# A change to a kernel

A Trainium2 kernel in raw Bass for eight cores. Each change is traced through the code before it is run; then its result is given, and at the end why.

## The inputs

From the reference program:

~~~python
D_MODEL = 1024
BATCH = 8
SEQ = 4096
DEPTH = 1
MEM_TOKENS = 256
RMS_EPS = 1e-5
D_MIX = D_MODEL
HEAD_DIM = 64
ATTN_WIDTH = D_MIX // 2
N_Q_HEADS = ATTN_WIDTH // HEAD_DIM
N_KV_HEADS = 2
Q_PER_KV = N_Q_HEADS // N_KV_HEADS
WINDOW = 128
ATTN_BLOCK = 128
ROT_DIM = HEAD_DIM // 4
ROPE_THETA = 500000.0
MAX_POS_OFFSET = 2048
SSD_WIDTH = D_MIX - ATTN_WIDTH
SSD_HEAD_DIM = 64
SSD_HEADS = SSD_WIDTH // SSD_HEAD_DIM
SSD_GROUPS = 2
SSD_HEADS_PER_GROUP = SSD_HEADS // SSD_GROUPS
SSD_STATE = 128
SSD_CONV = 4
SSD_CHUNK = 128
SSD_CONV_DIM = SSD_WIDTH + 2 * SSD_GROUPS * SSD_STATE
DT_MIN = 0.001
DT_MAX = 0.1
SPLIT_POINTS = (
    ATTN_WIDTH,
    ATTN_WIDTH + N_KV_HEADS * HEAD_DIM,
    ATTN_WIDTH + 2 * N_KV_HEADS * HEAD_DIM,
    ATTN_WIDTH + 2 * N_KV_HEADS * HEAD_DIM + SSD_WIDTH,
    ATTN_WIDTH + 2 * N_KV_HEADS * HEAD_DIM + SSD_WIDTH + SSD_CONV_DIM,
)
IN_PROJ_DIM = SPLIT_POINTS[-1] + SSD_HEADS
XATTN_HEADS = 4
XATTN_HEAD_DIM = 128
N_GROUPS = 4
~~~

The reference program's inputs, by name, type and shape, before any split over the cores:

~~~text
x: float32 [8, 4096, 1024]
mem: float32 [8, 256, 1024]
positions: int32 [8, 4096]
mix_norm_w: float32 [1, 1024]
w_in: float32 [1, 1024, 2312]
attn_sinks: float32 [1, 8]
ssd_conv_w: float32 [1, 4, 1024]
ssd_conv_b: float32 [1, 1024]
ssd_dt_bias: float32 [1, 8]
ssd_a_log: float32 [1, 8]
ssd_d: float32 [1, 8]
attn_out_norm_w: float32 [1, 512]
ssd_out_norm_w: float32 [1, 512]
w_out: float32 [1, 1024, 1024]
xattn_norm_w: float32 [1, 1024]
mem_norm_w: float32 [1, 1024]
xattn_w_q: float32 [1, 1024, 512]
xattn_w_kv: float32 [1, 1024, 1024]
xattn_w_o: float32 [1, 512, 1024]
ffn_norm_w: float32 [1, 1024]
router_group_w: float32 [1, 1024, 4]
router_group_b: float32 [1, 4]
router_expert_w: float32 [1, 1024, 32]
router_expert_b: float32 [1, 32]
expert_w_gate: float32 [1, 32, 1024, 256]
expert_w_up: float32 [1, 32, 1024, 256]
expert_w_down: float32 [1, 32, 256, 1024]
final_norm_w: float32 [1024]
~~~

## The kernel

This version passes the check below. Parts that the changes do not touch are left out, as marked.

~~~python
import numpy as np
import concourse.bass as bass
import concourse.mybir as mybir
from concourse.bass_utils import run_bass_kernel_spmd
F32 = mybir.dt.float32
BF16 = mybir.dt.bfloat16
I32 = mybir.dt.int32
AF = mybir.ActivationFunctionType
ALU = mybir.AluOpType
PI = float(np.pi)
D = 1024
NCORES = 8
SEQ = 4096
MEMT = 256
C_MIXW, C_XAW, C_MEMW, C_FFNW, C_CONVB, C_CONVW, C_INVF, C_MXN, NCOL = 0, 8, 16, 24, 32, 40, 72, 73, 81
R_SINK, R_DTB, R_ALOG, R_DSK, R_RB, R_FNW, NROW = 0, 8, 16, 24, 32, 68, 1092
REG = 4224
NT = 95
NRING = 11
OOB = 1 << 20
CASTP = 8.0
EPSC = 32.0 * float(np.sqrt(1e-5))
NXG, NXT = 4, 2
I_E, I_EM, I_G, I_GM, I_OFF, I_TOK2, I_TRI, I_TOK, I_K, NIOT = 0, 32, 64, 68, 72, 104, 136, 264, 296, 328
JORD = ((6, 7, 8, 9, 0, 4, 1), (4, 5, 0, 1, 2, 3), (2, 3, 5, 10, 11, 12, 13))
class Sched:
    def __init__(self, nc):
# ... lines 28 to 32 left out
        for e in self.eng:
            self.sem[e] = nc.alloc_semaphore("s_" + e)
# ... lines 35 to 48 left out
    def _model(self, e, reads, writes, dur, dma=False, occ=0.1, nb=0):
# ... lines 50 to 56 left out
        if dma:
            self.dfree = max(self.dfree, t) + nb / 190e3
            fin = max(fin, self.dfree + 2.0)
        self.efree[e] = t + occ if dma else fin
        if e == "pe":
            fin += 0.15
# ... lines 63 to 68 left out
    def _need(self, e, ev):
# ... lines 70 to 75 left out
        for k2, v2 in self.vc.get((k, v), {}).items():
            if self.waited[e].get(k2, 0) < v2:
                self.waited[e][k2] = v2
        s = self.sem[k] if k in self.sem else self.dsem[k]
        if self.defer is not None:
            self.defer[k] = (s, v)
        else:
            self.eng[e].wait_ge(s, v)
    def _deps(self, e, reads, writes):
        for b in list(reads) + list(writes):
            self._need(e, self.last_w.get(b))
        for b in list(writes) + [r for r in reads if isinstance(r, str) and r.startswith("ps")]:
            for ev in self.readers.get(b, ()):
                if b in writes or ev[0] != e:
                    self._need(e, ev)
    def _record(self, ev, reads, writes):
        for b in writes:
            self.last_w[b] = ev
            self.readers[b] = []
        for b in reads:
            d = dict(self.readers.get(b, []))
            d[ev[0]] = max(d.get(ev[0], 0), ev[1])
            self.readers[b] = list(d.items())
    def start_of(self, it):
# ... lines 100 to 102 left out
        elif kind == "dma":
            e, reads, writes, nb = a[0], a[4], a[5], it[2].get("not_before", 0.0)
        elif kind == "idma":
            e, reads, writes, nb = "pool", a[2], a[3], 0.0
        else:
            return 0.0
        t = max(self.efree[e], nb)
# ... lines 110 to 114 left out
    def emit(self, items):
        self.collect = None
        for (kind, a, kw) in items:
            if kind == "op":
                self.op(*a)
            elif kind == "dma":
                kw = dict(kw)
                nb = kw.pop("not_before", None)
                self.dma(*a, **kw)
            elif kind == "idma":
                self.idma(*a)
            else:
                a[0](*a[1])
    def op(self, e, fn, reads=(), writes=(), cost=0.5):
# ... lines 129 to 134 left out
        waits = list(self.defer.values())
# ... lines 136 to 150 left out
    def dma(self, q, out, in_, key, reads=(), writes=(), **kw):
        if self.collect is not None:
            self.collect.append(("dma", (q, out, in_, key, reads, writes), kw))
            return
        nb = 1
        for d_ in out.shape:
            nb *= int(d_)
        nb *= 2 if out.dtype == BF16 else 4
        self._model(q, reads, writes, 2.0 + nb / 150e3, dma=True, occ=(0.65 if q == "pool" else 0.4),
                    nb=nb * (1.5 if q == "pool" else 1.0))
        dk = ("d", key)
        if dk not in self.dsem:
            self.dsem[dk] = self.nc.alloc_semaphore("d_%d" % len(self.dsem))
            self.dcnt[dk] = 0
        self._deps(q, reads, writes)
        ins = self.eng[q].dma_start(out=out, in_=in_, **kw)
        self.dcnt[dk] += 16
        ins.then_inc(self.dsem[dk], 16)
        self.vc[(dk, self.dcnt[dk])] = dict(self.waited[q])
        self._record((dk, self.dcnt[dk]), reads, writes)
    def idma(self, fn, key, reads=(), writes=()):
        if self.collect is not None:
            self.collect.append(("idma", (fn, key, reads, writes), {}))
            return
        self._model("pool", reads, writes, 4.0, dma=True, occ=1.2)
        dk = ("d", key)
        if dk not in self.dsem:
            self.dsem[dk] = self.nc.alloc_semaphore("d_%d" % len(self.dsem))
            self.dcnt[dk] = 0
        self._deps("pool", reads, writes)
        ins = fn(self.eng["pool"])
        self.dcnt[dk] += 16
        ins.then_inc(self.dsem[dk], 16)
        self.vc[(dk, self.dcnt[dk])] = dict(self.waited["pool"])
        self._record((dk, self.dcnt[dk]), reads, writes)
    def fence(self, keys):
        for e in self.eng:
            for b in keys:
                self._need(e, self.last_w.get(b))
                for ev in self.readers.get(b, ()):
                    self._need(e, ev)
    def finish(self, q="sp"):
        for e in self.eng:
            if self.cnt[e] > 0:
                self._need(q, (e, self.cnt[e]))
        for dk, v in self.dcnt.items():
            if v > 0:
                self._need(q, (dk, v))
class Arena:
    def view(self, off, shape, dtype):
        save = self.off
        self.off = off
        a = self.alloc(shape, dtype)
        self.off = save
        return a
    def __init__(self, nc, nbytes):
        self.base = (nc.sbuf_base + 31) // 32 * 32
        self.t = nc.alloc_sbuf_tensor("arena", [128, nbytes // 4], F32)
        self.cap = nbytes
        self.off = 0
    def alloc(self, shape, dtype):
        esz = 2 if dtype == BF16 else 4
        n = int(np.prod(shape))
        nb = (n * esz + 31) // 32 * 32
# ... lines 215 to 225 left out
def build(T, stop=99):
    class _Stop(Exception):
        pass
    def chk(stage):
        if stop <= stage:
            raise _Stop()
    try:
        return _build(T, chk)
    except _Stop:
        pass
    return _NC[0]
_NC = [None]
def _build(T, chk):
    assert T % 512 == 0
    NCH = T // 128
    NST = T // 512
    TP = min(T, 2048)
    NPASS = T // TP
    NPC = TP // 128
    nc = bass.Bass("TRN2", target_bir_lowering=False)
    def din(name, shape, dt=F32):
        return nc.dram_tensor(name, list(shape), dt, kind="ExternalInput").ap()
# ... lines 248 to 265 left out
    out_d = nc.dram_tensor("out", [T, D], F32, kind="ExternalOutput").ap()
    x2_d = nc.dram_tensor("x2scr", [T, D], F32).ap()
    xn_d = nc.dram_tensor("xnscr", [T, D], BF16).ap()
    wb_d = nc.dram_tensor("wbscr", [32 * 128, 6144], BF16).ap()
    tg_d = nc.dram_tensor("trigtab", [4, 8, T], F32).ap()
    sl_d = nc.dram_tensor("slots", [33 * REG, 2], I32).ap()
    _NC[0] = nc
    S = Sched(nc)
    A = Arena(nc, 207 * 1024)
    _chk = chk
    def chk(stage):
        try:
            _chk(stage)
        except Exception:
            S.finish("sp")
            raise
    pst = nc.alloc_psum_tensor("pst", [128, 4096], F32)
    ps_i = [0]
    ps_busy = [False] * 8
    def PS():
        for _ in range(8):
            i = ps_i[0]
            ps_i[0] = (i + 1) % 8
            if not ps_busy[i]:
                return pst[:, i * 512:(i + 1) * 512], "ps%d" % i
        raise RuntimeError("no free PSUM bank")
    def PSa(n=1):
        while True:
            free = [(ps_i[0] + d) % 8 for d in range(8) if not ps_busy[(ps_i[0] + d) % 8]]
            if len(free) >= n:
                take = free[:n]
                for i in take:
                    ps_busy[i] = True
                ps_i[0] = (take[-1] + 1) % 8
                return [(pst[:, i * 512:(i + 1) * 512], "ps%d" % i) for i in take]
            yield
    def PSr(*keys):
        if S.collect is not None:
            S.collect.append(("call", (PSr, keys), {}))
            return
        for k in keys:
            ps_busy[int(k[2:])] = False
    def fsz(ap):
        n = 1
        for d in ap.shape[1:]:
            n *= int(d)
        return n
    def ecost(eng, out):
        n = fsz(out)
        if eng == "act":
            return 0.2 + n / 1250.0
        if eng == "pool":
            return 0.25 + n / 560.0
        return 0.12 + n / 900.0
    tset = {AF.Exp: 0, AF.Ln: 1, AF.Silu: 2, AF.Sin: 2}
    tcur = [0]
    def act(out, in_, func, R, W, **kw):
        c = ecost("act", out)
        if func in tset and tset[func] != tcur[0]:
            tcur[0] = tset[func]
            c += 1.3
        S.op("act", lambda e: e.activation(out=out, in_=in_, func=func, **kw), R, W, cost=c)
    def tt(eng, out, in0, in1, op, R, W):
        S.op(eng, lambda e: e.tensor_tensor(out=out, in0=in0, in1=in1, op=op), R, W, cost=ecost(eng, out))
    def ts(eng, out, in0, s1, s2, op0, op1, R, W):
        if op1 is None:
            S.op(eng, lambda e: e.tensor_scalar(out=out, in0=in0, scalar1=s1, scalar2=None, op0=op0), R, W,
                 cost=ecost(eng, out))
        else:
            S.op(eng, lambda e: e.tensor_scalar(out=out, in0=in0, scalar1=s1, scalar2=s2, op0=op0, op1=op1), R, W,
                 cost=ecost(eng, out))
    def stt(eng, out, in0, sc, in1, op0, op1, R, W):
        S.op(eng, lambda e: e.scalar_tensor_tensor(out=out, in0=in0, scalar=sc, in1=in1, op0=op0, op1=op1), R, W,
             cost=ecost(eng, out))
    def cp(eng, out, in_, R, W):
        if eng == "act":
            S.op(eng, lambda e: e.activation(out=out, in_=in_, func=AF.Copy), R, W, cost=ecost(eng, out))
        else:
            S.op(eng, lambda e: e.tensor_copy(out=out, in_=in_), R, W, cost=ecost(eng, out))
    def mm(lst, R, W):
        def f(e):
            first = None
            for (o, l, r, st, sp) in lst:
                i = e.matmul(o, lhsT=l, rhs=r, start=st, stop=sp)
                first = first or i
            return (first, i)
        c = sum(max(0.2, fsz(r) / 860.0) if l.dtype == F32 else max(0.09, fsz(r) / 1900.0)
                      for (o, l, r, st, sp) in lst)
        S.op("pe", f, R, W, cost=c)
    def tr(lst, idn, R, W):
        def f(e):
            first = None
            for (o, i_) in lst:
                i = e.transpose(out=o, in_=i_, identity=idn)
                first = first or i
            return (first, i)
        S.op("pe", f, R, W, cost=len(lst) * (0.3 if idn.dtype == F32 else 0.1))
    def recip(out, in_, R, W):
        S.op("dve", lambda e: e.reciprocal(out=out, in_=in_), R, W)
    def memset(eng, ap, v, W):
        S.op(eng, lambda e: e.memset(ap, v), (), W)
# ... lines 367 to 394 left out
    def rstd_chain(ss, rstd, inv_n, kss, krs):
        act(rstd, ss, AF.Ln, [kss, "epsc"], [krs], scale=inv_n, bias=epsc)
        act(rstd, rstd, AF.Exp, [krs], [krs], scale=-0.5)
# ... lines 398 to 401 left out
    def fold(W, src, st, kst, k, sc):
        n_ = fsz(W)
        S.dma("sp", st[:, 0:n_], src, "fold" + kst[0], writes=kst)
        if len(W.shape) == 2:
            ts("dve", W, st[:, 0:n_], sc, None, ALU.mult, None, kst + ["cols"], [k])
        else:
            tt("dve", W, st[:, 0:n_].rearrange("p (a b) -> p a b", a=8), sc, ALU.mult, kst + ["cols"], [k])
    def fold_gen(f):
        xv = xacts[1].rearrange("p a b -> p (a b)").bitcast(F32)
        mixw = cols[:, C_MIXW:C_MIXW + 8].unsqueeze(2)
        NFS = 5
# ... lines 413 to 443 left out
    COS = A.alloc([512], F32)
    SIN = A.alloc([512], F32)
# ... lines 446 to 468 left out
    MT = A.alloc([8, 128], BF16)
# ... lines 470 to 506 left out
    KWKV, KMEMX, KMEMN, KMEMT = ["Wo"], ["y1", "y2_0"], ["MT"], ["segc0", "segc1"]
# ... lines 508 to 548 left out
    for q_ in range(2):
        memset("pool", Vhs[q_][:, :, :, 64:65], 1.0, ["Vh%d_%d" % (q_, c) for c in range(5)])
        memset("pool", kThs[q_], 0.0, ["kTh%d" % q_])
    def XT(s_):
        return ["xT%d_%d" % (s_ % 2, j) for j in range(4)]
    def run_streams(gens):
        live = list(gens)
        order = {id(g_): i_ for i_, g_ in enumerate(live)}
        pend = {}
        idle = 0
        while live or pend:
            moved = False
            for g_ in list(live):
                if id(g_) in pend:
                    continue
                S.collect = []
                try:
                    next(g_)
                except StopIteration:
                    live.remove(g_)
                got, S.collect = S.collect, None
                if got:
                    pend[id(g_)] = got
                    moved = True
            if pend:
                best = min(pend, key=lambda k: (round(S.start_of(pend[k][0]), 2), order[k]))
                S.emit(pend.pop(best))
                moved = True
            idle = 0 if moved else idle + 1
            assert idle < 10000, "stream scheduler stuck"
        assert not any(ps_busy), "PSUM bank leaked by a stream"
    def rstd_g(ss, rstd, inv_n, kss, krs):
        act(rstd, ss, AF.Ln, [kss, "epsc"], [krs], scale=inv_n, bias=epsc)
        yield
        act(rstd, rstd, AF.Exp, [krs], [krs], scale=-0.5)
        yield
    def rstd_p(ss, rstd, kss, krs):
        n_ = fsz(ss)
        ts("pool", rstd, ss, 1e-5, None, ALU.add, None, [kss], [krs])
        yield
        tt("pool", rstd, rstd, nhalf[:, 0:n_], ALU.pow, [krs, "nhalf"], [krs])
        yield
    def a1_gen(s_, j0):
        xt_ = xT[s_ % 2]
        yield from wait(("rope", s_ - 2), ("conv", s_ - 2, 0), ("conv", s_ - 2, 1), ("a3", s_ - 2))
        for j in (j0, j0 + 2):
            n = s_ * 4 + j
            xs_, kx = xl0[j] if s_ == 0 else (xin[j0], "xin%d" % j0)
            kss, krs, kxn = "a1ss%d" % j0, "a1rs%d" % j0, "xn%d" % j0
            ssc = smA[:, j0 * 2:j0 * 2 + 1]
# ... lines 599 to 616 left out
    FL = {}
    def wait(*ks):
        while not all(FL.get(k) for k in ks):
            yield
    NCT = T // 16
    tgS = [t_[:, 0:NCT] for t_ in (rt1, rt2, attn, mixT.rearrange("p a b -> p (a b)").bitcast(F32))]
    def trig_all():
        KT = ["rt1", "rt2", "attn", "mixT"]
# ... lines 625 to 630 left out
        for (rows_, shift) in (((0, 1), PI / 2), ((2, 3), 0.0)):
# ... lines 632 to 643 left out
            for k in rows_:
                ov = mix[k // 2].bitcast(F32)[:, (k % 2) * 256:(k % 2) * 256 + NCT]
                ko = "mix%s%d" % ("AB"[k % 2], k // 2)
                act(ov, tga, AF.Sin, [KT[1]], [ko], scale=(-1.0 if k == 2 else 1.0))
                yield
                S.dma("sp", tg_d[k].rearrange("f (b c) -> (f b) c", b=16), ov, "tgw%d" % k, reads=[ko],
# ... lines 650 to 652 left out
    def trig_gen(s_):
        yield from wait(("rope", s_ - 1), "trigall")
        for (tab, ktab, k0) in ((COS, "COS", 0), (SIN, "SIN", 2)):
            for h in range(2):
                S.dma("sp", tab[h * 64:h * 64 + 16, :],
                      tg_d[k0:k0 + 2, :, s_ * 512:(s_ + 1) * 512].rearrange("k f c -> (k f) c"), ktab,
                      reads=["tg%d" % k0, "tg%d" % (k0 + 1)], writes=[ktab])
        yield
        FL[("trig", s_)] = True
    def proj_fm(s_, c, pb, kb):
        xt_ = xT[s_ % 2]
        mm([(pb, Wf[:, c, kc, :], xt_[:, kc, :], kc == 0, kc == 7) for kc in range(8)],
           ["Wf%d" % c] + XT(s_), [kb])
        return pb, kb
    def rope_gen(s_):
        q_ = s_ % 2
# ... lines 669 to 693 left out
    def conv_gen(s_, par):
        yield from wait(("ssd", s_ - 2), *[("a1", s_, j) for j in range(4)])
        for c in range(par, 8, 2):
            hb = c // 4
            yield from wait(("silu", s_, 0) if hb else ("silu", s_ - 1, 1), ("wf", 6 + c))
            (pa, ka), = yield from PSa(1)
            proj_fm(s_, 6 + c, pa, ka)
# ... lines 701 to 720 left out
    def silu_gen(s_):
        q_ = s_ % 2
# ... lines 723 to 725 left out
        for hb in range(2):
# ... lines 727 to 733 left out
            for c in range(hb * 4, hb * 4 + 4):
                act(xact[:, c, :], cacc[c % 4], AF.Silu, ["cacc%d" % (c % 4), "cols"], ["xact%d_%d" % (q_, c)],
                    bias=cols[:, C_CONVB + c:C_CONVB + c + 1])
            for i, j in enumerate((2 * hb, 2 * hb + 1)):
                act(zs[j], pz[i][0], AF.Silu, [pz[i][1]], ["zs%d_%d" % (q_, j)])
                PSr(pz[i][1])
            yield
            FL[("silu", s_, hb)] = True
        FL[("conv", s_, 0)] = FL[("conv", s_, 1)] = True
    def a3_gen(s_):
        q_ = s_ % 2
# ... lines 745 to 751 left out
        for j in range(4):
# ... lines 753 to 756 left out
            yield
            cp("dve", Vh[:, 1 + j, :, 0:64], p2[:, 0:128].rearrange("p (g d) -> p g d", g=2), [k2], ["Vh%d_%d" % (q_, 1 + j)])
            yield
            tt("dve", dtt[:, j, :], p2[:, 128:136], rows[:, R_DTB:R_DTB + 8], ALU.add, [k2, "rows"], [kdt])
# ... lines 761 to 779 left out
    def swa_gen(s_):
        q_ = s_ % 2
# ... lines 782 to 785 left out
        for j in range(4):
            n = s_ * 4 + j
            tok = slice(j * 128, (j + 1) * 128)
            blocks = [0, 1] if n > 0 else [1]
            for g in range(2):
                pS = yield from PSa(2)
# ... lines 792 to 809 left out
                for i in range(4):
                    for b in blocks:
                        o_ = b * 256 + (i // 2) * 128
                        lst.append((pO[:, i * 65:(i + 1) * 65], Pb[i % 2][:, o_:o_ + 128], Vh[:, j + b, g, :],
                                    b == blocks[0], b == blocks[-1]))
                mm(lst, ["P0", "P1", "Vh%d_%d" % (q_, j), "Vh%d_%d" % (q_, j + 1)], [kO])
                yield
                pOv = pO[:, 0:260].rearrange("p (i d) -> p i d", i=4)
# ... lines 818 to 833 left out
    def ssdF_gen(s_):
# ... lines 835 to 837 left out
        XACT = ["xact%d_%d" % (p_, c) for c in range(8)]
# ... lines 839 to 895 left out
    def ssdT_gen(s_):
        p_ = s_ % 2
        xact, zs = xacts[p_], zss[p_]
        XACT = ["xact%d_%d" % (p_, c) for c in range(8)]
        for j in range(4):
# ... lines 901 to 908 left out
            mm([(pyo[:, g * 256:(g + 1) * 256], xact[:, 6 + g, tok],
                 Sbf[:, g * 4:(g + 1) * 4, :].rearrange("p h d -> p (h d)"), True, True) for g in range(2)],
               XACT + ["Sbf"], [kyo])
            yield
            mm([(pst_[:, g * 256:(g + 1) * 256], xsB_[:, 512 + g * 128:512 + (g + 1) * 128],
                 xdte_[:, g * 4:(g + 1) * 4, :].rearrange("p h d -> p (h d)"), True, True) for g in range(2)],
               [kxs, kxd], [kst])
            yield
            tt("dve", Sst, Sst, ed[:, 1, j, :].unsqueeze(2).to_broadcast([128, 8, 64]), ALU.mult, ["Sst", kec], ["Sst"])
            yield
            tt("dve", Sst, Sst, pst_.rearrange("p (h d) -> p h d", h=8), ALU.add, ["Sst", kst], ["Sst"])
            PSr(kst)
            yield
            cp("act", Sbf, Sst, ["Sst"], ["Sbf"])
            yield
            tt("dve", y1, pyo.rearrange("p (h d) -> p h d", h=8), ed[:, 0, j, :].unsqueeze(2).to_broadcast([128, 8, 64]),
               ALU.mult, [kyo, kec], ["y1"])
            PSr(kyo)
            yield
            tt("dve", y1, y1, y2s[q_], ALU.add, ["y1", "y2_%d" % q_], ["y1"])
            yield
            y1f = y1.rearrange("p h d -> p (h d)")
            tt("pool", y1f, y1f, zs[j], ALU.mult, ["y1", "zs%d_%d" % (p_, j)], ["y1"])
            yield
            for g in range(2):
                act(junk[:, 0:256], y1f[:, g * 256:(g + 1) * 256], AF.Square, ["y1"], ["junk", "sdss"], scale=1.0 / 16,
                    accum_out=smA[:, 12 + g:13 + g])
                yield
            yield from rstd_p(smA[:, 12:14], smA[:, 14:16], "sdss", "sdrs")
            yield from wait(("op", n - 2))
            for g in range(2):
                ts("dve", mix[j % 2][:, 512 + g * 256:512 + (g + 1) * 256], y1f[:, g * 256:(g + 1) * 256],
                   smA[:, 14 + g:15 + g], None, ALU.mult, None, ["y1", "sdrs"], ["mixB%d" % (j % 2)])
                yield
            FL[("ssd_c", n)] = True
            FL[("ssdT", n)] = True
        FL[("ssd", s_)] = True
    def op_gen(s_):
        for j in range(4):
            n = s_ * 4 + j
            kx = "xrs%d" % (n % 2)
            xr = xrs[n % 2]
            S.dma("sp", xr, x_d[n * 128:(n + 1) * 128, :], kx, writes=[kx])
            yield
            yield from wait(("swa_c", n), ("ssd_c", n))
            (pb, kb), = yield from PSa(1)
            pbb = pb.bitcast(BF16)
            mx_ = mix[j % 2]
            tr([(pbb[:, c * 128:(c + 1) * 128], mx_[:, c * 128:(c + 1) * 128]) for c in range(8)], identb,
               ["mixA%d" % (j % 2), "mixB%d" % (j % 2), "identb"], [kb])
            yield
            FL[("op", n)] = True
            cp("act", mixT.rearrange("p c t -> p (c t)"), pbb, [kb], ["mixT"])
            PSr(kb)
            yield
            for hf in range(2):
                (po, ko), = yield from PSa(1)
                mm([(po, mixT[:, kc, :], Wo[:, kc, hf * 512:(hf + 1) * 512], kc == 0, kc == 7) for kc in range(8)],
                   ["mixT", "Wo"], [ko])
                yield
                tt("dve", xr[:, hf * 512:(hf + 1) * 512], po, xr[:, hf * 512:(hf + 1) * 512], ALU.add,
                   [ko, kx], [kx])
                PSr(ko)
                yield
            S.dma("sp", x2_d[n * 128:(n + 1) * 128, :], xr, kx, reads=[kx], writes=["x2d%d" % n])
            yield
    def cast_gen():
        yield from wait(("rope", 0))
        t_ = max(S.efree.values())
        for e_ in range(32):
            for q_ in range(3):
                cs = slice(q_ * 2048, (q_ + 1) * 2048)
                S.dma("pool", wb_d[e_ * 128:(e_ + 1) * 128, cs], we_d[e_ * 128:(e_ + 1) * 128, cs],
                      "wb%d" % e_, writes=["wb%d" % e_], not_before=t_)
                t_ += CASTP
                yield
    for k_ in ("swa", "ssd", "op", "ssdT", "rope"):
        FL[(k_, -1)] = True
        FL[(k_, -2)] = True
    for (tab, ktab, v_) in ((COS, "COS", 1.0), (SIN, "SIN", 0.0)):
        memset("pool", tab, v_, [ktab])
    for k_ in (("silu", -1, 1), ("conv", -1, 0), ("conv", -1, 1), ("conv", -2, 0), ("conv", -2, 1), ("a3", -1), ("a3", -2)):
        FL[k_] = True
    def chain(f, *a):
        for s_ in range(NST):
            yield from f(s_, *a)
    def wo_gen():
        yield from wait("memkv")
        for kc in range(8):
            fold(Wo[:, kc, :], wo_d[kc * 128:(kc + 1) * 128, :], xrs[kc % 2], ["xrs%d" % (kc % 2)], "Wo",
                 cols[:, C_MXN + kc:C_MXN + kc + 1])
            yield
        FL["wo"] = True
    def ops_gen():
        yield from wait("wo")
        yield from chain(op_gen)
    def mem_gen():
        yield from wait("wkv")
        yield from memkv_gen()
        FL["memkv"] = True
    run_streams([trig_all(), ops_gen(), chain(ssdT_gen), chain(ssdF_gen), chain(swa_gen), cast_gen(), chain(a3_gen), chain(rope_gen),
                 chain(conv_gen, 0), chain(conv_gen, 1), chain(silu_gen), chain(a1_gen, 0), chain(a1_gen, 1),
                 fold_gen(0), fold_gen(1), fold_gen(2), fold_gen(3), fold_gen(4), post_gen(), wo_gen(), mem_gen(), chain(trig_gen)])
    chk(9)
    A_keys = list(S.last_w.keys())
    A.off = mark0
    S.fence(A_keys)
    WR_off = A.off
    WR = A.alloc([NRING, 6144], BF16)
    endring = A.off
    iot = A.alloc([NIOT], F32)
    trisb = A.alloc([128], BF16)
    onesb = A.alloc([128], BF16)
    posf4 = [A.alloc([4], F32) for _ in range(2)]
    fl4 = A.alloc([4], F32)
    cumf = A.alloc([32], F32)
    cumb = A.alloc([32], BF16)
    smB = A.alloc([32], F32)
    rstdm = A.alloc([NCH], F32)
    markM = A.off
    NPRE = 5
    A.off = mark0 + NPRE * 12288
    fnr = A.alloc([1024], F32)
    yacc = A.alloc([8, 1024], F32)
    Wxq = A.alloc([8, 512], BF16)
    Wxo = A.alloc([4, 1024], BF16)
    Wr32 = A.alloc([8, 36], F32)
    x2nT = A.alloc([8, 512], BF16)
    assert A.off <= endring
    A.off = markM
    x2n = [A.alloc([1024], BF16) for _ in range(2)]
    x3n = [A.alloc([1024], BF16) for _ in range(2)]
    qxT = A.alloc([4, 512], BF16)
    PxT = [A.alloc([512], BF16) for _ in range(4)]
    oTs = [A.alloc([4, 512], BF16) for _ in range(2)]
    rden = [A.alloc([512], F32) for _ in range(2)]
    x3T32 = A.alloc([8, 512], F32)
    lgT = A.alloc([512], F32)
    lg4 = A.alloc([4, 36], F32)
    rs = A.alloc([4, 12], F32)
    r44 = [A.alloc([4, 4], F32) for _ in range(4)]
    r432 = [A.alloc([4, 32], F32) for _ in range(5)]
    ohsb = A.alloc([4, 32], BF16)
    posi = A.alloc([8], I32)
    prt = A.alloc([8, 2], I32)
    prtf = prt.rearrange("p a b -> p (a b)").bitcast(F32).rearrange("p (a b) -> p a b", b=2)
    S.dma("sp", x3T32, xq_d.rearrange("(c p) n -> p c n", p=128), "Wxq", writes=["x3T"])
    S.dma("pool", Wxo, xo_d.rearrange("(c p) n -> p c n", p=128), "Wxo", writes=["Wxo"])
    S.dma("sp", iot, iot_d, "iot", writes=["iot"])
    S.dma("sp", fnr, fnr_d, "fnr", writes=["fnr"])
    S.dma("sp", Wr32, wr_d.rearrange("(c p) n -> p c n", p=128), "Wr32", writes=["Wr32"])
    for q_ in range(4):
        tt("dve", Wxq[:, 2 * q_:2 * q_ + 2, :], x3T32[:, 2 * q_:2 * q_ + 2, :],
           cols[:, C_XAW + 2 * q_:C_XAW + 2 * q_ + 2].unsqueeze(2).to_broadcast([128, 2, 512]), ALU.mult,
           ["x3T", "cols"], ["Wxq"])
    tt("dve", Wr32, Wr32, cols[:, C_FFNW:C_FFNW + 8].unsqueeze(2).to_broadcast([128, 8, 36]), ALU.mult,
       ["Wr32", "cols"], ["Wr32"])
    cp("dve", trisb, iot[:, I_TRI:I_TRI + 128], ["iot"], ["trisb"])
    cp("dve", onesb, ones, ["ones"], ["onesb"])
    memset("dve", cumf, 0.0, ["cumf"])
    memset("dve", cumb, 0.0, ["cumb"])
    NSTP = NCH // 4
    def load_w(e_, sl):
        S.dma("sp", WR[:, sl, :], wb_d[e_ * 128:(e_ + 1) * 128, :], "Wp%d" % e_, reads=["wb%d" % e_], writes=["Wp%d" % e_])
    FB = {}
    def waitb(*ks):
        while not all(FB.get(k) for k in ks):
            yield
    def la_gen(par):
        ssc, rsc = smB[:, par * 2:par * 2 + 1], smB[:, par * 2 + 1:par * 2 + 2]
        kss, krs, kxn = "lass%d" % par, "lars%d" % par, "x2n%d" % par
        for s_ in range(NSTP):
            yield from waitb(("xo", s_ - 2, 0), ("xo", s_ - 2, 1))
            for j in (par, par + 2):
                ci = s_ * 4 + j
                ky = "y%d" % (ci % 8)
                ya = yacc[:, ci % 8, :]
                S.dma("sp", ya, x2_d[ci * 128:(ci + 1) * 128, :], ky, reads=["x2d%d" % ci], writes=[ky])
                yield
                act(junk, ya, AF.Square, [ky], ["junk", kss], accum_out=ssc)
                yield
                yield from rstd_g(ssc, rsc, 1.0 / D, kss, krs)
                act(x2n[par], ya, AF.Copy, [ky, krs], [kxn], scale=rsc)
                yield
                yield from waitb(("qx", s_ - 1))
                (pb, kb), = yield from PSa(1)
                pbb = pb.bitcast(BF16)
                tr([(pbb[:, c * 128:(c + 1) * 128], x2n[par][:, c * 128:(c + 1) * 128]) for c in range(8)], identb,
                   [kxn, "identb"], [kb])
                yield
                cp("dve", x2nT[:, :, j * 128:(j + 1) * 128], pbb.rearrange("p (c t) -> p c t", c=8), [kb], ["x2nT%d" % j])
                PSr(kb)
                yield
            FB[("la", s_, par)] = True
    X2 = ["x2nT%d" % j for j in range(4)]
    def xa_gen():
        for s_ in range(NSTP):
            yield from waitb(("la", s_, 0), ("la", s_, 1))
            for h in range(4):
                (pb, kb), = yield from PSa(1)
                mm([(pb, Wxq[:, kc, h * 128:(h + 1) * 128], x2nT[:, kc, :], kc == 0, kc == 7) for kc in range(8)],
                   ["Wxq"] + X2, [kb])
                yield
                act(qxT[:, h, :], pb, AF.Copy, [kb], ["qxT"])
                PSr(kb)
                yield
            FB[("qx", s_)] = True
            yield from waitb(("xo", s_ - 2, 0), ("xo", s_ - 2, 1))
            oT = oTs[s_ % 2]
            for h in range(4):
                px = [PxT[(h % 2) * 2 + m] for m in range(2)]
                kpx = ["PxT%d" % ((h % 2) * 2 + m) for m in range(2)]
                for m in range(2):
                    (pb, kb), = yield from PSa(1)
                    mm([(pb, KmT[:, h, m * 128:(m + 1) * 128], qxT[:, h, :], True, True)], ["KmT", "qxT"], [kb])
                    yield
                    act(px[m], pb, AF.Exp, [kb], [kpx[m]], scale=float(128 ** -0.5))
                    PSr(kb)
                    yield
                (pD, kD), (pO, kO) = yield from PSa(2)
                mm([(pD, onesb, px[m], m == 0, m == 1) for m in range(2)], kpx + ["onesb"], [kD])
                yield
                mm([(pO, Vm[:, m, h, 0:128], px[m], m == 0, m == 1) for m in range(2)], kpx + ["Vm"], [kO])
                yield
                recip(rden[h % 2], pD, [kD], ["rden%d" % (h % 2)])
                PSr(kD)
                yield
                tt("dve", oT[:, h, :], pO, rden[h % 2], ALU.mult, [kO, "rden%d" % (h % 2)], ["oT%d_%d" % (s_ % 2, h)])
                PSr(kO)
                yield
            FB[("xa", s_)] = True
    def xo_gen(par):
        ssc = smB[:, 12 + par:13 + par]
        kss = "xoss%d" % par
        for s_ in range(NSTP):
            yield from waitb(("xa", s_), ("rt", s_ - 2))
            oT = oTs[s_ % 2]
            KOT = ["oT%d_%d" % (s_ % 2, h) for h in range(4)]
            for j in (par, par + 2):
                ci = s_ * 4 + j
                ky = "y%d" % (ci % 8)
                ya = yacc[:, ci % 8, :]
                kx3 = "x3n%d" % par
                for hf in range(2):
                    (po, ko), = yield from PSa(1)
                    mm([(po, oT[:, kc, j * 128:(j + 1) * 128], Wxo[:, kc, hf * 512:(hf + 1) * 512], kc == 0, kc == 3)
                        for kc in range(4)], KOT + ["Wxo"], [ko])
                    yield
                    tt("dve", ya[:, hf * 512:(hf + 1) * 512], po, ya[:, hf * 512:(hf + 1) * 512], ALU.add,
                       [ko, ky], [ky])
                    PSr(ko)
                    yield
                S.dma("sp", out_d[ci * 128:(ci + 1) * 128, :], ya, "x3s%d" % (ci % 8), reads=[ky], writes=["x3d%d" % ci])
                act(junk, ya, AF.Square, [ky], ["junk", kss], accum_out=ssc)
                yield
                krm = "rstdm%d" % ci
                yield from rstd_g(ssc, rstdm[:, ci:ci + 1], 1.0 / D, kss, krm)
                stt("dve", x3n[par], ya, rstdm[:, ci:ci + 1], fnr, ALU.mult, ALU.mult, [ky, krm, "fnr"], [kx3])
                yield
                S.dma("sp", xn_d[ci * 128:(ci + 1) * 128, :], x3n[par], kx3, reads=[kx3], writes=["xnd%d" % ci])
                yield
                yield from waitb(("lgm", s_ - 1))
                for hb in range(2):
                    (pb, kb), = yield from PSa(1)
                    tr([(pb[:, c * 128:(c + 1) * 128], ya[:, (hb * 4 + c) * 128:(hb * 4 + c + 1) * 128])
                        for c in range(4)], identf, [ky, "identf"], [kb])
                    yield
                    act(x3T32[:, hb * 4:(hb + 1) * 4, j * 128:(j + 1) * 128], pb.rearrange("p (c t) -> p c t", c=4), AF.Copy,
                        [kb], ["x3T%d" % j] + (["x3T"] if s_ == 0 else []))
                    PSr(kb)
                    yield
            FB[("xo", s_, par)] = True
    def red(out, in_, op, R, W):
        S.op("dve", lambda e: e.tensor_reduce(out=out, in_=in_, axis=mybir.AxisListType.X, op=op), R, W,
             cost=ecost("dve", in_))
    def bc_in(ap, n):
        return ap.unsqueeze(2).to_broadcast([128, 4, n])
    def bc_out(ap, n):
        return ap.unsqueeze(1).to_broadcast([128, 4, n])
    def rt_gen():
# ... lines 1189 to 1193 left out
        for s_ in range(NSTP):
            yield from waitb(("xo", s_, 0), ("xo", s_, 1))
            lg = lg4
            KL = ["lg"]
# ... lines 1198 to 1216 left out
            G, E = lg[:, :, 0:4], lg[:, :, 4:36]
# ... lines 1218 to 1253 left out
                    yield
            tt("dve", ohsb, oh1, oh2, ALU.add, ["oh1", "oh2"], ["ohsb"])
            yield
            (pr, kr), = yield from PSa(1)
            lst = []
            for j in range(4):
                o = pr[:, j * 32:(j + 1) * 32]
                lst.append((o, trisb, ohsb[:, j, :], True, False))
                for i in range(j):
                    lst.append((o, onesb, ohsb[:, i, :], False, False))
                lst.append((o, onesb, cumb, False, True))
            mm(lst, ["trisb", "onesb", "ohsb", "cumb"], [kr])
            yield
            tt("dve", df, m2, m1, ALU.subtract, ["m1", "m2"], ["df"])
            yield
            act(df, df, AF.Exp, ["df"], ["df"])
            yield
            tt("dve", posf, pr[:, 0:128].rearrange("p (j e) -> p j e", j=4), bc_out(iot[:, I_OFF:I_OFF + 32], 32), ALU.add,
               [kr, "iot"], ["posf"])
            PSr(kr)
            yield
            ts("dve", dn, df, 1.0, None, ALU.add, None, ["df"], ["dn"])
            yield
            recip(dn, dn, ["dn"], ["dn"])
            yield
            tt("dve", fl4, c1, c2, ALU.is_gt, ["c1", "c2"], ["fl4"])
            yield
            stt("dve", prt[:, 0:4, 0], fl4, 8192.0, iot[:, I_TOK + s_ * 4:I_TOK + s_ * 4 + 4], ALU.mult, ALU.add,
                ["fl4", "iot"], ["prt0"])
            yield
            stt("dve", prt[:, 4:8, 0], fl4, -8192.0, iot[:, I_TOK2 + s_ * 4:I_TOK2 + s_ * 4 + 4], ALU.mult, ALU.add,
                ["fl4", "iot"], ["prt1"])
            yield
            tt("dve", prtf[:, 0:4, 1], dn, gg, ALU.mult, ["dn", "gg"], ["prt0"])
            yield
            tt("dve", prtf[:, 4:8, 1], gg, prtf[:, 0:4, 1], ALU.subtract, ["gg", "prt0"], ["prt1"])
            yield
            for i, (oh_, ko) in enumerate(((oh1, "oh1"), (oh2, "oh2"))):
                tt("dve", tmp, oh_, posf, ALU.mult, [ko, "posf"], ["tmp"])
                yield
                red(posf4[i], tmp, ALU.add, ["tmp"], ["pos%d" % i])
                yield
                cp("dve", posi[:, i * 4:(i + 1) * 4], posf4[i], ["pos%d" % i], ["posi%d" % i])
                yield
                for j in range(4):
                    q_ = i * 4 + j
                    S.idma(lambda e: e.indirect_dma_start(
                        out=sl_d, out_offset=bass.IndirectOffsetOnAxis(ap=posi[:, q_:q_ + 1], axis=0),
                        in_=prt[:, q_, :], in_offset=None), "sl%d" % q_,
                        reads=["posi%d" % i, "prt%d" % i, "slots"], writes=["sl%d" % q_])
                    yield
            red(tmp[:, 0, :], ohsb.rearrange("p j e -> p e j"), ALU.add, ["ohsb"], ["tmp"])
            yield
            tt("dve", cumf, cumf, tmp[:, 0, :], ALU.add, ["cumf", "tmp"], ["cumf"])
            yield
            cp("dve", cumb, cumf, ["cumf"], ["cumb"])
            yield
            FB[("rt", s_)] = True
    for q_ in (-1, -2):
        FB[("xo", q_, 0)] = True
        FB[("xo", q_, 1)] = True
        FB[("rt", q_)] = True
        FB[("qx", q_)] = True
        FB[("lgm", q_)] = True
    def pre_gen():
        t_ = max(S.efree.values()) + 40.0
        for e_ in range(NPRE):
            for q_ in range(3):
                cs = slice(q_ * 2048, (q_ + 1) * 2048)
                S.dma("sp", WR[:, e_, cs], wb_d[e_ * 128:(e_ + 1) * 128, cs], "Wp%d" % e_, reads=["wb%d" % e_],
                      writes=["Wp%d" % e_], not_before=t_)
                t_ += 18.0
                yield
    run_streams([la_gen(0), la_gen(1), xa_gen(), xo_gen(0), xo_gen(1), rt_gen(), pre_gen()])
    chk(11)
    A.off = markM
    S.fence([k for k in S.last_w.keys() if not k.startswith("Wp")])
    cnt = A.alloc([32], F32)
    nt_ = A.alloc([32], F32)
    tca = [A.alloc([32], F32) for _ in range(2)]
    tc_ = A.alloc([16], F32)
    prm = A.alloc([4], F32)
    pri = A.alloc([128], I32)
    gi = A.alloc([1], I32)
    off_w = A.off
    wsel = A.alloc([1024], F32)
    spr = A.view(off_w, [128, 2], I32)
    sprf = spr.rearrange("p a b -> p (a b)").bitcast(F32).rearrange("p (a b) -> p a b", b=2)
    vf = A.view(off_w + 1024, [2, 128], F32)
    itok = A.alloc([96], I32)
    fl = A.alloc([96], F32)
    omf = A.alloc([96], F32)
    wt_ = A.alloc([96], F32)
    xg = [A.alloc([1024], BF16) for _ in range(4)] + [A.view(off_km + i * 2048, [1024], BF16) for i in range(NXG - 4)]
    xgT = [A.alloc([8, 128], BF16) for _ in range(2)] + [A.view(off_rows + i * 2048, [8, 128], BF16) for i in range(NXT - 2)]
    sg = [A.alloc([256], F32) for _ in range(2)]
    hb_ = [A.alloc([256], BF16) for _ in range(2)]
    hT = [A.alloc([2, 128], BF16) for _ in range(2)]
    zb = [A.alloc([1032], F32) for _ in range(4)]
    ot = [A.alloc([1024], F32) for _ in range(3)]
    cmp_ = ot[2].rearrange("p (a b) -> p a b", a=32)
    for i in range(NXG):
        memset("pool", xg[i], 0.0, ["xg%d" % i])
    for i in range(4):
        memset("pool", zb[i][:, 0:1024], 0.0, ["zb%d_0" % i, "zb%d_1" % i])
        memset("pool", zb[i][:, 1024:1025], EPSC, ["zb%d_1" % i])
    pc, kc_ = PS()
    mm([(pc[:, 0:32], onesb, cumb, True, True)], ["onesb", "cumb"], [kc_])
    cp("dve", cnt.rearrange("p (i g) -> p i g", g=4), pc[:, 0:32].rearrange("p (g i) -> p i g", g=4), [kc_], ["cnt"])
    tt("dve", cmp_, cnt.unsqueeze(2).to_broadcast([128, 32, 32]),
       iot[:, I_K:I_K + 32].unsqueeze(1).to_broadcast([128, 32, 32]), ALU.is_gt, ["cnt", "iot"], ["cmp"])
    red(nt_, cmp_, ALU.add, ["cmp"], ["nt"])
    cur, kcur = nt_, "nt"
    for i, sh in enumerate((1, 2, 4, 8, 16)):
        nx, knx = tca[i % 2], "tca%d" % (i % 2)
        tt("dve", nx[:, sh:32], cur[:, sh:32], cur[:, 0:32 - sh], ALU.add, [kcur], [knx])
        cp("dve", nx[:, 0:sh], cur[:, 0:sh], [kcur], [knx])
        cur, kcur = nx, knx
    col = [tc_[:, i:i + 1] for i in range(16)]
    eid, tst, kk, ge1, ge2, lt32, s12, w_ = col[0:8]
    iop = iot[:, I_TOK:I_TOK + 1]
    g32 = cmp_[:, 0, :]
    g32b = cmp_[:, 1, :]
    ts("dve", g32, cur, iop, None, ALU.is_le, None, [kcur, "iot"], ["cmp"])
    red(eid, g32, ALU.add, ["cmp"], ["eid"])
    tt("dve", g32b, g32, nt_, ALU.mult, ["cmp", "nt"], ["cmp2"])
    red(tst, g32b, ALU.add, ["cmp2"], ["tst"])
    tt("dve", kk, iop, tst, ALU.subtract, ["iot", "tst"], ["kk"])
    stt("dve", gi, eid, 33.0, kk, ALU.mult, ALU.add, ["eid", "kk"], ["gi"])
    SLK = ["sl%d" % q_ for q_ in range(8)]
    S.idma(lambda e: e.indirect_dma_start(
        out=spr.rearrange("p a b -> p (a b)")[0:96, :], out_offset=None,
        in_=sl_d.rearrange("(a b) o -> a (b o)", b=128),
        in_offset=bass.IndirectOffsetOnAxis(ap=gi[0:96, 0:1], axis=0)), "spr", reads=["gi"] + SLK, writes=["spr"])
    ts("dve", ge1, eid, NRING - 0.5, None, ALU.is_ge, None, ["eid"], ["ge1"])
    ts("dve", ge2, eid, 2 * NRING - 0.5, None, ALU.is_ge, None, ["eid"], ["ge2"])
    tt("dve", s12, ge1, ge2, ALU.add, ["ge1", "ge2"], ["s12"])
    stt("dve", s12, s12, -float(NRING), eid, ALU.mult, ALU.add, ["s12", "eid"], ["s12"])
    memset("dve", prm[:, 0:1], 0.0, ["prm"])
    ts("dve", prm[:, 1:2], s12, 6144.0, 6144.0 * (NRING - 1), ALU.mult, ALU.min, ["s12"], ["prm"])
    ts("dve", lt32, eid, 31.5, None, ALU.is_lt, None, ["eid"], ["lt32"])
    tt("dve", lt32, lt32, ge1, ALU.mult, ["lt32", "ge1"], ["lt32"])
    ts("dve", w_, kk, 0.0, None, ALU.is_equal, None, ["kk"], ["w_"])
    tt("dve", prm[:, 2:3], w_, lt32, ALU.mult, ["w_", "lt32"], ["prm"])
    ts("dve", prm[:, 3:4], eid, 31.0, 128.0, ALU.min, ALU.mult, ["eid"], ["prm"])
    pp, kp_ = PS()
    tr([(pp[0:4, 0:128], prm)], identf, ["prm", "identf"], [kp_])
    cp("dve", pri[0:4, :], pp[0:4, 0:128], [kp_], ["pri"])
    cp("dve", vf[0:96, 0, :], spr[0:96, :, 0], ["spr"], ["vf0"])
    cp("dve", vf[0:96, 1, :], sprf[0:96, :, 1], ["spr"], ["vf1"])
    pv, kv_ = PS()
    tr([(pv[:, 0:96], vf[0:96, 0, :]), (pv[:, 96:192], vf[0:96, 1, :])], identf[0:96, 0:96], ["vf0", "vf1", "identf"], [kv_])
    ts("dve", fl, pv[:, 0:96], 8191.5, None, ALU.is_ge, None, [kv_], ["fl"])
    stt("dve", itok, fl, -8192.0, pv[:, 0:96], ALU.mult, ALU.add, ["fl", kv_], ["itok"])
    cp("dve", wt_, pv[:, 96:192], [kv_], ["wt_"])
    ts("dve", omf, fl, -1.0, 1.0, ALU.mult, ALU.add, ["fl"], ["omf"])
    sqo = jwide[:, 0:1025]
    fnw = rows[:, R_FNW:R_FNW + 1024]
    def vload(e, row, t, mx):
        S._deps(e, ["pri"], [])
        return nc.values_load(pri[row:row + 1, t:t + 1], engines=[EN[e]], min_val=0, max_val=mx,
                              skip_runtime_bounds_check_because="the table is computed from counts that bound it")
    EN = {"pe": mybir.EngineType.PE, "sp": mybir.EngineType.SP}
    WRf = WR.rearrange("p r n -> p (r n)")
    XND = ["xnd%d" % c for c in range(NCH)]
    X3D = ["x3d%d" % c for c in range(NCH)]
    def rfree(e, i0):
        S.eng[e].get_value_cache().barrier()
        for i in range(i0, nc.next_id()):
            for nm in ("%s_tmp_%d" % (e.upper(), i), "%s_tmp_load_arena_%d" % (e.upper(), i)):
                try:
                    nc.lookup_reg(nm)
                except ValueError:
                    continue
                if nm not in keep:
                    S.eng[e].free_register(bass.RegisterHandle(nm, EN[e]))
    keep = set()
    bnd = nc.gpsimd.alloc_register("bnd")
    nc.gpsimd.reg_mov(bnd, T - 1)
    def wcond(u):
        i0 = nc.next_id()
        c = vload("sp", 2, u, 1)
        so = vload("sp", 1, u, (NRING - 1) * 6144)
        wr = vload("sp", 3, u, 31 * 128)
        S.dma("sp", WRf[:, bass.ds(so, 6144)], wb_d[bass.ds(wr, 128), :], "Wc%d" % (u % NRING),
              reads=["wb%d" % e_ for e_ in range(32)], writes=["Wc%d" % (u % NRING)], cond=c)
        rfree("sp", i0)
    def gather(t):
        S.idma(lambda e: e.indirect_dma_start(
            out=xg[t % NXG], out_offset=None, in_=xn_d,
            in_offset=bass.IndirectOffsetOnAxis(ap=itok[:, t:t + 1], axis=0),
            bounds_check=bnd, oob_is_err=False), "xg%d" % (t % NXG), reads=["itok"] + XND, writes=["xg%d" % (t % NXG)])
    def ZK(t):
        return ["zb%d_0" % (t % 4), "zb%d_1" % (t % 4)]
    def zgather(t):
        S.idma(lambda e: e.indirect_dma_start(
            out=zb[t % 4][:, 0:1024], out_offset=None, in_=out_d,
            in_offset=bass.IndirectOffsetOnAxis(ap=itok[:, t:t + 1], axis=0),
            bounds_check=bnd, oob_is_err=False), "zg%d" % (t % 4),
            reads=["itok"] + X3D + ["zs%d" % u for u in range(0, t - 3)], writes=ZK(t))
    def zscat(t):
        S.idma(lambda e: e.indirect_dma_start(
            out=out_d, out_offset=bass.IndirectOffsetOnAxis(ap=itok[:, t:t + 1], axis=0),
            in_=ot[t % 3], in_offset=None, bounds_check=bnd, oob_is_err=False), "zs%d" % (t % 3),
            reads=["itok", "ot%d" % (t % 3)], writes=["zs%d" % t])
    def bank(i):
        return pst[:, i * 512:(i + 1) * 512], "ps%d" % i
    def tT(t):
        pb, kb = bank(t % 2)
        pbb = pb.bitcast(BF16)
        tr([(pbb[:, c * 128:(c + 1) * 128], xg[t % NXG][:, c * 128:(c + 1) * 128]) for c in range(8)], identb,
           ["xg%d" % (t % NXG), "identb"], [kb])
    def tTe(t):
        pb, kb = bank(t % 2)
        cp("act", xgT[t % NXT].rearrange("p c t -> p (c t)"), pb.bitcast(BF16), [kb], ["xgT%d" % (t % NXT)])
    SO = {}
    def wkeys(t):
        return ["Wc%d" % (t % NRING)] + (["Wp%d" % t] if t < NRING else [])
    def gU(t):
        pb, kb = bank(2 + t % 2)
        i0 = nc.next_id()
        SO[t] = vload("pe", 1, t, (NRING - 1) * 6144)
        keep.clear()
        keep.add(SO[t].val.handles[0].name)
        mm([(pb, xgT[t % NXT][:, kc, :], WRf[:, bass.ds(SO[t] + kc * 512, 512)], kc == 0, kc == 7) for kc in range(8)],
           ["xgT%d" % (t % NXT)] + wkeys(t), [kb])
        rfree("pe", i0)
    def hid(t):
        pb, kb = bank(2 + t % 2)
        act(sg[t % 2], pb[:, 0:256], AF.Silu, [kb], ["sg%d" % (t % 2)])
        tt("dve", hb_[t % 2], sg[t % 2], pb[:, 256:512], ALU.mult, ["sg%d" % (t % 2), kb], ["h%d" % (t % 2)])
    def hTr(t):
        pb, kb = bank(4)
        pbb = pb.bitcast(BF16)
        tr([(pbb[:, c * 128:(c + 1) * 128], hb_[t % 2][:, c * 128:(c + 1) * 128]) for c in range(2)], identb,
           ["h%d" % (t % 2), "identb"], [kb])
        cp("act", hT[t % 2].rearrange("p c t -> p (c t)"), pbb[:, 0:256], [kb], ["hT%d" % (t % 2)])
    dn_i = [0]
    def dN(t):
        so = SO.pop(t)
        i0 = nc.next_id()
        for hf in range(2):
            pb, kb = bank(5 + dn_i[0] % 3)
            dn_i[0] += 1
            kz = "zb%d_%d" % (t % 4, hf)
            zh = zb[t % 4][:, hf * 512:(hf + 1) * 512]
            mm([(pb, hT[t % 2][:, f, :], WRf[:, bass.ds(so + (4096 + f * 1024 + hf * 512), 512)], f == 0, f == 1)
                for f in range(2)], ["hT%d" % (t % 2)] + wkeys(t), [kb])
            stt("dve", zh, pb, wt_[:, t:t + 1], zh, ALU.mult, ALU.add, [kb, "wt_", kz], [kz])
        rfree("pe", i0)
        S.eng["pe"].free_register(so.val.handles[0])
    def sq(t):
        ss = smB[:, 16 + t % 4:17 + t % 4]
        act(sqo, zb[t % 4][:, 0:1025], AF.Square, ZK(t), ["junk", "fss%d" % (t % 4)], scale=1.0 / 32, accum_out=ss)
    def fin1(t):
        ss = smB[:, 16 + t % 4:17 + t % 4]
        kss = "fss%d" % (t % 4)
        tt("pool", ss, ss, nhalf[:, 0:1], ALU.pow, [kss, "nhalf"], [kss])
    def fin2(t):
        ss = smB[:, 16 + t % 4:17 + t % 4]
        kss = "fss%d" % (t % 4)
        ts("dve", wsel, fnw, fl[:, t:t + 1], omf[:, t:t + 1], ALU.mult, ALU.add, ["fl", "omf", "rows2"],
           ["wsel"] + (["spr", "vf0", "vf1"] if t == 0 else []))
        ts("dve", ss, ss, fl[:, t:t + 1], omf[:, t:t + 1], ALU.mult, ALU.add, [kss, "fl", "omf"], [kss])
        stt("dve", ot[t % 3], zb[t % 4][:, 0:1024], ss, wsel, ALU.mult, ALU.mult, ZK(t) + [kss, "wsel"],
            ["ot%d" % (t % 3)] + (["cmp", "cmp2"] if t == 2 else []))
    for t in range(NXG):
        gather(t)
    zgather(0)
    for t in range(2):
        tT(t)
        tTe(t)
    gU(0)
    hid(0)
    for t in range(NT + 2):
        if t < NT:
            if NPRE + t < NRING:
                load_w(NPRE + t, NPRE + t)
            if t >= 1 and t + NRING - 1 < NT:
                wcond(t + NRING - 1)
            if t + 2 < NT:
                tT(t + 2)
            if t + NXG < NT:
                gather(t + NXG)
            hTr(t)
            if t + 2 < NT:
                tTe(t + 2)
# ... lines 1541 to 1555 left out
def _prep_shared(inp):
# ... lines 1557 to 1564 left out
    def rot(wc, nh):
        w3 = wc.reshape(D, nh, 64).copy()
        r = w3.copy()
        r[:, :, 0:8] = w3[:, :, 8:16]
        r[:, :, 8:16] = w3[:, :, 0:8]
        return r.reshape(D, nh * 64)
# ... lines 1571 to 1576 left out
    for m_ in range(128):
        d_ = m_ % 64
        k_ = m_ + 8 if d_ < 8 else (m_ - 8 if d_ < 16 else m_)
        rotm[k_, m_] = 1.0
    wt = np.ascontiguousarray(np.concatenate([z, v, dt], axis=1))
# ... lines 1582 to 1587 left out
    def colv(vv):
        return np.asarray(vv, f32).reshape(8, 128).T
# ... lines 1590 to 1643 left out
def run(inp, T, stop=99):
    shared = _prep_shared(inp)
    nc = build(T, stop)
    in_maps = []
    for b in range(NCORES):
        m = dict(shared)
        m["x"] = np.ascontiguousarray(np.asarray(inp["x"], np.float32)[b, :T])
        m["mem"] = np.ascontiguousarray(np.asarray(inp["mem"], np.float32)[b])
        m["pos"] = np.ascontiguousarray(np.tile(np.asarray(inp["positions"], np.int32)[b, :T].reshape(16, T // 16), (8, 1)))
        in_maps.append(m)
    res = run_bass_kernel_spmd(nc, in_maps, core_ids=list(range(NCORES)))
    return np.stack([np.asarray(r["out"], np.float32) for r in res.results], axis=0)
def kernel(**inputs):
    return run(inputs, SEQ)
~~~

## The check

Each version is built for the chip and then run in the instruction-level simulator with its race detector on. The run must end, and the outputs must be finite and agree with the reference within bounds. A version can fail by a data race, a semaphore race, a deadlock, NaN or inf, wrong values, a read of memory that it has not written, or a refusal by the build. The simulator fills memory that was never written with NaN and refuses most reads of bytes that still belong to an earlier tile. The race detector takes semaphore waits and drains, with what follows from them, as order. Queue order serves between TensorE's matmuls and transposes, except in the row-tile case below; on another engine it does not order a compute instruction's write after an earlier compute instruction's read, whatever the distance. It also counts as data races, when nothing orders them, two engines on one PSUM bank and 32-partition quadrant, reads included; two matmuls from different row tiles of one tiling mode into one bank and quadrant; and two Pool instructions in which different Q7 cores both read or both write the same 16 partitions, the cores being counted from each operand's start partition. A wait on an engine's compute instruction covers its earlier compute instructions. Most reads of SBUF or PSUM bytes last written under another tensor's name are refused, padding included.

## Change 1, to the kernel above

~~~diff
--- before.py
+++ after.py
@@ -975,8 +975,8 @@
     def cast_gen():
         yield from wait(("rope", 0))
         t_ = max(S.efree.values())
-        for e_ in range(32):
-            for q_ in range(3):
+        for i_ in range(96):
+                e_, q_ = i_ // 12 * 4 + i_ % 4, i_ // 4 % 3
                 cs = slice(q_ * 2048, (q_ + 1) * 2048)
                 S.dma("pool", wb_d[e_ * 128:(e_ + 1) * 128, cs], we_d[e_ * 128:(e_ + 1) * 128, cs],
                       "wb%d" % e_, writes=["wb%d" % e_], not_before=t_)
~~~

### Trace

1. There is one hunk, in `cast_gen`. The nest `for e_ in range(32)` / `for q_ in range(3)` becomes `for i_ in range(96)` with `e_, q_ = i_ // 12 * 4 + i_ % 4, i_ // 4 % 3`. It touches the order of the Pool-queue cast DMAs from `we_d` to DRAM `wb_d`, the semaphores of keys `wb0`..`wb31`, and the order in which the stream scheduler sees them. No SBUF tile, PSUM bank or shape is touched.

2. Does the nesting still parse? The added assignment stands at 16 spaces, the level of the retained `cs = ...`, `S.dma(...)`, `t_ += CASTP` and `yield`. All of these belong to the single loop, whose header is at 8 spaces. One DMA and one yield occur per trip, 96 as before.

3. Does the index formula cover each (expert, third) pair once?
   - Trips 0..3 give e=0,1,2,3 with q=0. Trips 4..7 give e=0..3 with q=1. Trips 8..11 give e=0..3 with q=2.
   - Trip 12 gives 12//12*4+0 = 4 and 3%3 = 0. Middle trip 50 gives 50//12 = 4, so e = 16+2 = 18, with 12%3 = 0. Trip 95 gives 7*4+3 = 31 and 23%3 = 2.
   - In general, 12 trips make a block of four experts by three thirds, and eight blocks make 32 experts. Rows run to 31*128+128 = 4096, and columns end at 3*2048 = 6144, which matches `wb_d` at `[32 * 128, 6144]`. Nothing is missed, repeated or out of bounds.

4. Can two in-flight DMAs now share a semaphore, so that a wait is met by mixed increments? The Trainium skill's page on DMA warns that a partial fill from a later transfer can satisfy an earlier wait.
   - The key is `"wb%d" % e_`, and `dma` allocates `dsem[dk]` per key. Trips 0..3 therefore use four different semaphores, each heading to 16.
   - Trip 4 (e=0, q=1) has `writes=["wb0"]`. `_deps` calls `self._need(e, self.last_w.get(b))` with `(("d","wb0"), 16)`. The visible tail of `_need` puts `wait_ge(s, 16)` on Pool before the issue. Trip 8 waits for 32 the same way.
   - At most one DMA per semaphore is pending at any time, so the values 16, 32 and 48 each have one meaning. The skip lines at the head of `_need` are left out, but Pool has no earlier wait on `wb0` that would cover 16.

5. Is the inherited knowledge in `vc` still sound when experts interleave? `self.vc[(dk, cnt)] = dict(self.waited[q])` is recorded after Pool's waits and describes what Pool had already waited for at issue. Completion of that DMA implies those waits passed. For trip 5 (e=1, q=1), the dictionary includes wb0 at 16, which Pool did wait for in trip 4. No claim exceeds a real wait.

6. Do the readers still see all three thirds? After trip 8, `last_w["wb0"]` is count 48, and 48 needs every increment of all three DMAs. Expert 31 reaches 48 at trip 95. `run_streams` empties every stream before `A_keys` is taken, and `S.fence(A_keys)` makes each engine need `wb0`..`wb31`. `pre_gen`, `load_w` (reads `wb%d`) and `wcond` (reads all 32) come later. The new order does not outrun them.

7. Could Pool block for ever? Its new waits are on DMAs already issued on its own queue, with no data source but `we_d`, an external input. More casts may be outstanding: about four, where the old order allowed about two across an expert boundary. Each moves 128 rows of 2048 elements. The skill's hang page names too many descriptors on the Pool queue as a hazard, but gives no count that four plain row copies reach; this is a small residue. No cycle among waits arises.

8. Does a shifted schedule expose another stream? `not_before` still steps by `CASTP = 8.0`. The modelled finish of a 524288-byte output is near 2 + 3.5 µs, below 8 unless DMA backs up, so the interleave shifts emission order little. Whatever order results, the printed operations take their waits from `_deps` keys, and bank ownership goes through `PSa`/`PSr`. Bodies left out (`_model`, `start_of`, `rope_gen` and others) cannot be traced here.

9. Forecast: a pass. The riskiest new access is the second-third write such as trip 4 to `wb0` while wb1..wb3 are in flight. It is closed by `ins.then_inc(self.dsem[dk], 16)` on a per-expert semaphore together with `_need` on `last_w`. What remains is the queue depth of step 7 and the reordered emission of step 8, neither of which the printed lines turn into a fault.

Verdict before the run: it passes the check (chance of passing: 92 in 100).

### Result

The version passed the check. It also gave the right result on a Trainium2 chip.

## Why change 1 passed

A near version failed with a semaphore race:

~~~text
SemaphoreRace: SP (I-8193) waits for semaphore $129 d_24 >= 16, which can be met by Pool (I-698) (incremented it to 16) and also by Pool (I-812) (incremented it to 48): on hardware the wait may pass after either.
~~~

From that version to this one:

~~~diff
--- before.py
+++ after.py
@@ -976,9 +976,9 @@
         yield from wait(("rope", 0))
         t_ = max(S.efree.values())
-        for e_ in range(32):
-            for q_ in range(3):
+        for i_ in range(96):
+                e_, q_ = i_ // 12 * 4 + i_ % 4, i_ // 4 % 3
                 cs = slice(q_ * 2048, (q_ + 1) * 2048)
                 S.dma("pool", wb_d[e_ * 128:(e_ + 1) * 128, cs], we_d[e_ * 128:(e_ + 1) * 128, cs],
-                      "wb%d" % e_, writes=["wb%d_%d" % (e_, q_)], not_before=t_)
+                      "wb%d" % e_, writes=["wb%d" % e_], not_before=t_)
                 t_ += CASTP
                 yield
@@ -1070,5 +1070,5 @@
     NSTP = NCH // 4
     def load_w(e_, sl):
-        S.dma("sp", WR[:, sl, :], wb_d[e_ * 128:(e_ + 1) * 128, :], "Wp%d" % e_, reads=["wb%d_2" % e_], writes=["Wp%d_2" % e_])
+        S.dma("sp", WR[:, sl, :], wb_d[e_ * 128:(e_ + 1) * 128, :], "Wp%d" % e_, reads=["wb%d" % e_], writes=["Wp%d" % e_])
     FB = {}
     def waitb(*ks):
@@ -1321,6 +1321,6 @@
             for q_ in range(3):
                 cs = slice(q_ * 2048, (q_ + 1) * 2048)
-                S.dma("sp", WR[:, e_, cs], wb_d[e_ * 128:(e_ + 1) * 128, cs], "Wp%d" % e_, reads=["wb%d_2" % e_],
-                      writes=["Wp%d_%d" % (e_, q_)], not_before=t_)
+                S.dma("sp", WR[:, e_, cs], wb_d[e_ * 128:(e_ + 1) * 128, cs], "Wp%d" % e_, reads=["wb%d" % e_],
+                      writes=["Wp%d" % e_], not_before=t_)
                 t_ += 18.0
                 yield
@@ -1437,5 +1437,5 @@
         wr = vload("sp", 3, u, 31 * 128)
         S.dma("sp", WRf[:, bass.ds(so, 6144)], wb_d[bass.ds(wr, 128), :], "Wc%d" % (u % NRING),
-              reads=["wb%d_2" % e_ for e_ in range(32)], writes=["Wc%d" % (u % NRING)], cond=c)
+              reads=["wb%d" % e_ for e_ in range(32)], writes=["Wc%d" % (u % NRING)], cond=c)
         rfree("sp", i0)
     def gather(t):
@@ -1469,5 +1469,5 @@
     SO = {}
     def wkeys(t):
-        return ["Wc%d" % (t % NRING)] + (["Wp%d_2" % t] if t < NRING else [])
+        return ["Wc%d" % (t % NRING)] + (["Wp%d" % t] if t < NRING else [])
     def gU(t):
         pb, kb = bank(2 + t % 2)
~~~

The change could most easily have broken at the semaphore shared by an expert's three casts. What keeps it right is `writes=["wb%d" % e_]`. The second and third casts of an expert find the earlier one in `last_w`, so `_deps` has Pool wait for 16, then 32, before issuing. Each count then has one meaning, and the last count, 48, covers all thirds.

The near version keeps the old loop order, so the order is not what failed. It has `writes=["wb%d_%d" % (e_, q_)]` while the semaphore key stays `"wb%d" % e_`; it also splits the `Wp` keys, which the message does not name. The three casts no longer wait for each other, yet all count on one semaphore. The message shows this: SP's wait for `d_24 >= 16` can be met by Pool I-698, which took it to 16, or by I-812, which took it to 48. The later readers there name `wb%d_2`, whose count is 48, so the wait for 16 is likely from `S.fence(A_keys)`, on a first-third key; the message does not say.

The rule rests on the message and the skill's DMA page: two DMAs in flight on one semaphore can fill an intermediate count between them.

The trace in hindsight. The forecast was right, and step 4 decided it, with step 6 for the readers.

Step 7 is false in "about four": trips 12 to 15 open new experts and wait for none of trips 8 to 11, so eight casts can be outstanding at the first block boundary. The waits alone allow more later, and more than its "about two" in the old order, since Pool waits for no expert's last third before the fence. Step 8 is false in "near 2 + 3.5 µs": for Pool `nb` is scaled by 1.5, so `dfree` adds about 4.1 and `dfree + 2.0` gives about 6.1, still below 8.

The pass and the chip run settle the queue-depth and reordering doubts for this version. Step 4 leaned on the left-out head of `_need`; step 8 on unprinted bodies.

To carry over. When DMAs that share a completion semaphore are reordered or their dependency keys are split, check that each later one still waits for the earlier one's full count before it is issued, or is ordered after every wait for a count that does not include it.
